# A change to a kernel

A Trainium2 kernel in raw Bass. Each change is traced through the code before it is run; then its result is given, and at the end why.

## The inputs

From the reference program:

~~~python
D_MODEL = 1024
BATCH = 1
SEQ = 256
DEPTH = 1
N_META = 16
EPS = 1e-6
D_HY = 512
HY_GROUPS = 8
HY_SHORT = 3
HY_EMB = 33
HY_BANDS = (HY_EMB - 1) // 2
HY_FFN = 64
HY_TARGET = 1e-2
HY_DECAY_HI = 0.3
HY_DECAY_LO = 1.5
D_RG = 1024
RG_HEADS = 8
RG_HEAD_DIM = D_RG // RG_HEADS
RG_CONV = 4
RG_C = 8.0
PEER_HEADS = 8
N_KEYS = 128
N_EXPERTS = N_KEYS * N_KEYS
D_KEY = 256
D_HALF = D_KEY // 2
PEER_TOPK = 16
PEER_CHUNK = 16
D_IN = 3 * D_HY + 2 * D_RG + 2 * D_MODEL
DEPTH_2 = 2
N_A = DEPTH_2 // 2
N_B = DEPTH_2 - N_A
HEAD_DIM = 64
CHUNK = 128
N_SG = 12
SG_WIDTH = N_SG * HEAD_DIM
DIL_PAIRS = ((128, 1), (512, 4), (2048, 16))
HEADS_PER_DIL = 4
N_DIL_HEADS = HEADS_PER_DIL * len(DIL_PAIRS)
DIL_Q_WIDTH = N_DIL_HEADS * HEAD_DIM
DIL_OUT_WIDTH = HEADS_PER_DIL * HEAD_DIM
N_MEM = 256
MEM_HEADS = 4
MEM_WIDTH = MEM_HEADS * HEAD_DIM
N_EXPERTS_2 = 16
N_EXPERT_GROUPS = 4
EXPERTS_PER_GROUP = N_EXPERTS_2 // N_EXPERT_GROUPS
TOP_K = 2
D_EXPERT = 1024
MOE_BLOCK = 128
def setup_inputs(seed=0):
    out = dict(first_inputs(seed))
    for name, value in second_inputs(seed + 1).items():
        if name != "x":
            out[name + "_2"] = value
    return out
def setup_inputs(seed=0):
    import zlib
    import numpy as np
    out = dict(_drawn_inputs(seed))
    spreads = {}
    factors = {'rg_gate_b': 4.338, 'sg_ln_g_2': 8.0, 'sg_ln_b_2': 8.0, 'hy_freq': 2.734}
    for name, (base, spread) in spreads.items():
        noise = np.random.default_rng([zlib.crc32(name.encode()), seed]).standard_normal(out[name].shape)
        drawn = base * np.exp(spread * noise) if base else spread * noise
        out[name] = __import__('jax').numpy.asarray(drawn.astype(out[name].dtype))
    for name, factor in factors.items():
        out[name] = (out[name] * factor).astype(out[name].dtype)
    return out
~~~

## The kernel

This version passes the check below. Parts that the changes do not touch are left out, as marked.

~~~python
import math
from contextlib import ExitStack
import numpy as np
import concourse.bass as bass
from concourse import mybir
F32 = mybir.dt.float32
U32 = mybir.dt.uint32
ALU = mybir.AluOpType
ACT = mybir.ActivationFunctionType
X_AXIS = mybir.AxisListType.X
P = 128
D = 1024
DC = D // P
T = 256
TT = T // P
NM = 16
L = T + NM
EPS = 1e-6
D_HY = 512
HT = D_HY // P
# ... lines 21 to 23 left out
RH = D_RG // P
RG_CONV = 4
RG_C = 8.0
D_IN = 3 * D_HY + 2 * D_RG + 2 * D
PROJ_TILES = D_IN // P
# ... lines 29 to 34 left out
PH = 8
NKEYS = 128
TOPK = 16
# ... lines 38 to 52 left out
ATT_SCALE = 1.0 / math.sqrt(HD)
BIG = 1e30
TWO_PI_HI = 6.28125
TWO_PI_LO = 2 * math.pi - TWO_PI_HI
# ... lines 57 to 63 stand in the diff
    COL[_name] = NCOLS
    NCOLS += _w
class Room:
    def __init__(self, total, at=0):
# ... lines 68 to 91 left out
class MemoryHeads:
    def __init__(self, K, sem, tile, xt, qt, sb, pt, stats, out, turn_banks, query_bank, score_banks, p_banks, value_bank):
        cut = K.cut
# ... lines 95 to 97 left out
        self.XT = cut(xt, P, DC, P)
# ... lines 99 to 103 left out
        self.s_mm = sem("heads_x_turned_queries_scores_p_turned_values")
        self.s_act = sem("heads_xT_qT_exps_pT")
        self.s_vec = sem("heads_max_out")
    def tensor_turn(self, pe):
        K, t = self.K, self.tile
        for n in range(2):
            for c in range(4):
                m = pe.transpose(K.bank[self.turn_banks[n]][:, c * P:(c + 1) * P], K.h_res[:, t, (4 * n + c) * P:(4 * n + c + 1) * P], K.ident)
            m.then_inc(self.s_mm, 1)
    def scalar_turned(self, act, a):
        for n in range(2):
            act.wait_ge(self.s_mm, HX_TURNED + n + 1)
            a.activation(self.XT[:, 4 * n:4 * n + 4, :], self.K.bank[self.turn_banks[n]][:, :].rearrange("p (a b) -> p a b", a=4),
                         ACT.Copy).then_inc(self.s_act, 1)
    def tensor_queries(self, te, pe):
# ... lines 119 to 125 left out
        m.then_inc(self.s_mm, 1)
    def scalar_queries(self, act, a):
        act.wait_ge(self.s_mm, HQ_MM)
        a.activation(self.QT, self.K.bank[self.query_bank][:, 0:MEM_PAIRS * P].rearrange("p (a b) -> p a b", a=MEM_PAIRS),
                     ACT.Copy).then_inc(self.s_act, 1)
    def tensor_scores(self, te, pe):
        K = self.K
        te.wait_ge(self.s_act, HQ_COPIED)
        for p in range(MEM_PAIRS):
            for j in range(2):
                r = slice(j * HD, (j + 1) * HD)
                m = pe.matmul(K.bank[self.score_banks[j]][:, p * T:(p + 1) * T], self.QT[r, p, :], K.MKT[0][r, p, :], start=True, stop=True)
                if p == MEM_PAIRS - 1:
                    m.then_inc(self.s_mm, 1)
    def vector_scores(self, ve, do, v):
        K = self.K
        do(v.memset(self.LSUM_ALL, 0.0))
        for j in range(2):
            ve.wait_ge(self.s_mm, HS_MM + j + 1)
# ... lines 145 to 147 left out
    def scalar_exps(self, act, a):
        for j in range(2):
            act.wait_ge(self.s_vec, H_MAX + j + 1)
            for p in range(MEM_PAIRS):
                a.activation(self.SB[:, j, p, :], self.SB[:, j, p, :], ACT.Exp, bias=self.NEGM[:, p, j:j + 1],
                             accum_out=self.LSUM[:, p, j:j + 1]).then_inc(self.s_act, 1)
    def tensor_p_turned(self, te, pe):
        K = self.K
        for j in range(2):
# ... lines 157 to 161 left out
            m.then_inc(self.s_mm, 1)
    def scalar_p_turned(self, act, a):
        for j in range(2):
            act.wait_ge(self.s_mm, HP_TURNED + j + 1)
            a.activation(self.PT[:, j, :, :], self.K.bank[self.p_banks[j]][:, :].rearrange("p (a b) -> p a b", a=2 * MEM_PAIRS),
                         ACT.Copy).then_inc(self.s_act, 1)
    def tensor_values(self, te, pe):
# ... lines 169 to 176 left out
        m.then_inc(self.s_mm, 1)
    def vector_values(self, ve, do, v):
        ve.wait_ge(self.s_act, HP_COPIED)
        do(v.reciprocal(self.RL_ALL, self.LSUM_ALL))
        ve.wait_ge(self.s_mm, HV_MM)
# ... lines 182 to 184 left out
def front_stage(K):
    nc, cut, bank, sem, d, ident, H = K.nc, K.cut, K.bank, K.sem, K.dram, K.ident, K.h_res
    v, a, pe = nc.vector, nc.scalar, nc.tensor
    R = TOPK
    UNITS = TT * PH
    HP = 2 * PH
    Q = 4
    QUADS = R // Q
    HALF = P // 2
    SLOTS_FIRST, SLOTS_ALL, PICKS_FIRST = 8, 12, 48
    LATE_TILES = PROJ_TILES - T_G2
    at = Room(K.cols)
    scan = at.take(4 * RH * L)
    ring = at.take(2 * DC * 512)
    early = at.take(DC * D)
    spec = at.take(DC * D)
    nT = at.take(DC * L)
    tail = at.take((PROJ_TILES - T_RG) * T)
    gatew = at.take(4 * RH * P)
    ii = at.take(RH * L)
    th = at.take(RH * L)
    COLS = cut(at.take(NCOLS), P, NCOLS)
    SM = cut(at.take(290), P, 290)
    NT = cut(nT, P, DC, L)
    RING = [cut(ring + k * DC * 512, P, DC, 512) for k in range(2)]
# ... lines 210 to 231 left out
    HCV = cut(hc, P, 3 * HT, L)
    YHY = cut(hc + HT * L, P, HT, T)
    hids = hc + 3 * HT * L
    ZT = cut(hids, HY_EMB, L)
    HID = cut(hids, P, L)
    assert hids + L <= nT
    GATEW = cut(gatew, P, 4 * RH, P)
    HYOUT = cut(gatew, P, HT, D)
    II = cut(ii, P, RH, L)
    YRG = cut(ii, P, DC, T)
    TH = cut(th, P, RH, L)
    DECAY = cut(ii, P, 2, 3, D_HY)
    RG, G1, G2 = (cut(tail + n * DC * T, P, DC, T) for n in range(3))
    W1, W2, HB = SM[0:HY_EMB, 0:64], SM[0:HY_FFN, 64:128], SM[0:HY_FFN, 128:132]
    LT = [SM[:, 140 + 16 * n:156 + 16 * n] for n in range(8)]
    LAMC, NLAMC = LT[6], LT[7]
    SS, RSTD = SM[:, 280:283], SM[:, 284:287]
    ONE = SM[:, 288:289]
    SLOT = [cut(base + n * 2 * D, P, 2 * D) for base in (ring, early, spec) for n in range(4)]
    WQ = [cut(base, P, DC, 4 * P) for base in (spec, spec + DC * 4 * P, scan, scan + DC * 4 * P)]
    XF = [cut(tail, P, D), cut(nT, P, D)]
    GF = cut(tail + D, P, D)
    S = [cut(base, P, PH, 2, NKEYS) for base in (th, tail + DC * T)]
    S_FLAT = [cut(base, P, PH * 2 * NKEYS) for base in (th, tail + DC * T)]
    DIAG = cut(nT + D, P, R, HALF)
# ... lines 257 to 263 stand in the diff
    QT = cut(mid.take(4 * P), P, 4, P)
    EQ = [cut(base, P, 2, R, R) for base in (ring + DC * 512, ii)]
    CAND = cut(mid.take(R * R), P, R * R)
    TS = cut(mid.take(2 * R), P, 2, R)
    TI = cut(mid.take(2 * R), P, 2, R).bitcast(U32)
    TIF = cut(mid.take(2 * R), P, 2, R)
    CS = cut(mid.take(R), P, R)
    CI = cut(mid.take(R), P, R).bitcast(U32)
    CJ = cut(mid.take(2 * R), P, 2, R).bitcast(U32)
    CF = cut(mid.take(2 * R), P, 2, R)
    E12 = cut(mid.take(2 * R), P, 2, R)
    late = Room(ii + RH * L, ii + D)
    DOTS, GELU, WGT = (cut(late.take(UNITS * R), P, UNITS, R) for n in range(3))
    IDX = cut(scan + DC * D, P, 4, R).bitcast(U32)
    EXPS = cut(scan + DC * D + 4 * R, P, 4, R)
    MEMT = cut(scan + KV_COLS, P, DC, T)
    WMEM = [cut(base, P, DC, MEM_W) for base in (scan + KV_COLS + DC * T, gatew)]
# ... lines 281 to 292 left out
    PSS, PMS, PROOT, NEG, FSS = few[:, 0:4], few[:, 4:6], few[:, 6:8], few[:, 8:9], few[:, 10:12]
# ... lines 294 to 297 left out
    TURN_BANKS = ((6, 7), (0, 1))
    HY_BANKS = (6, 7, 2, 3)
    US_BANKS = ((4, 5), (6, 7), (2, 3))
    QUERIES = ((0, 0, 0, 2, 4, 5), (0, 0, 2, 4, 6, 7)) + tuple(
# ... lines 302 to 309 left out
    GROUPS = [(n * Q, n * Q + Q) for n in range(UNITS * QUADS - 1)]
# ... lines 311 to 314 left out
    slot_of, landed, freed = [], [], []
# ... lines 316 to 325 left out
        for g, (qt, k, lo, hi, _, _) in enumerate(QUERIES):
            if (qt, k) == (t, h // 2) and lo <= h % 2 * 2 < hi:
                return g + 1
    def col(name, n=0):
        return COLS[:, COL[name] + n:COL[name] + n + 1]
# ... lines 331 to 339 left out
    s_mm, s_ev = sem("mix_proj_mm"), sem("mix_proj")
# ... lines 341 to 348 left out
    s_hom, s_hg, s_rom, s_mg, s_wm, s_res = (sem("mix_" + n) for n in (
        "hyout_mm", "hyout_gated", "rgout_mm", "merged", "wout_mm", "residual"))
    s_gain, s_keys = sem("peer_gains_in"), sem("peer_keys_in")
    s_wq = [sem(f"peer_wq{k}_in") for k in range(4)]
    s_ones = sem("peer_diag_ones")
    s_psq, s_pms, s_proot, s_xf, s_tr, s_xt = (sem("peer_" + n) for n in ("squares", "meansq", "root", "xn", "turned", "xT"))
    s_qm, s_q, s_sm, s_s = sem("peer_q_mm"), sem("peer_qT"), sem("peer_score_mm"), sem("peer_scores")
    s_cs, s_neg, s_ex, s_idx = sem("peer_chosen"), sem("peer_minus_top"), sem("peer_exp"), sem("peer_indices")
# ... lines 357 to 367 left out
    with nc.Block() as block:
        @block.sync
        def _(sp):
            sp.dma_start(H[:, :, :], d["x"].rearrange("(m p) n -> p m n", p=P)).then_inc(s_x, 16)
# ... lines 372 to 379 left out
            def fill(b):
                if b >= 2:
                    sp.wait_ge(s_mm, b * 4 - 4)
# ... lines 383 to 391 left out
            sp.dma_start(HYOUT, d["hy_out"][0].rearrange("p (c n) -> p c n", c=HT)).then_inc(s_hyo, 16)
# ... lines 393 to 398 left out
            sp.dma_start(GF, d["g_ffn"].partition_broadcast(P)).then_inc(s_gain, 16)
# ... lines 400 to 402 left out
            sp.wait_ge(s_ymm, HT)
# ... lines 404 to 406 left out
            sp.dma_start(KEYS, d["keysT"]).then_inc(s_keys, 16)
# ... lines 408 to 425 left out
            sp.wait_ge(s_idx, UNITS)
            sp.wait_ge(s_xf, TT)
            sp.wait_ge(s_row[slot_of[-1]], landed[-1])
            sp.dma_start(WINA, d["w_in0"].rearrange("(c p) n -> p c n", p=P)[:, :, 512:1024]).then_inc(s_win_a, 16)
            sp.wait_ge(s_xf, TT + TT)
            for n, at, lo in (("b", WIN_B, 1024), ("c", WIN_C, 0)):
                sp.dma_start(cut(at, P, DC, 512), d["w_in0"].rearrange("(c p) n -> p c n", p=P)[:, :, lo:lo + 512]).then_inc(K.s_win[n], 16)
        @block.gpsimd
        def _(pool):
            nc.gpsimd.memset(ident, 0.0).then_inc(K.s_ident, 1)
            pool.wait_ge(K.s_ident, 1)
            nc.gpsimd.affine_select(out=ident, in_=ident, compare_op=ALU.not_equal, fill=1.0, base=0,
                                    pattern=[[-1, P]], channel_multiplier=1).then_inc(K.s_ident, 1)
            pool.wait_ge(s_x, 32)
            for k in range(2):
                for c, (t0, n) in ((0, TC[0]), (2, TC[2])):
                    for dst, src in ((DECAY, "decay"), (DFT, "dft")):
                        if c == 0:
                            pool.dma_start(dst[:, k, 0:2, :], d[src][k, 0:2 * P, :].rearrange(
                                "(c p) n -> p c n", p=P)).then_inc(s_dft, 16)
                        else:
# ... lines 447 to 459 stand in the diff
                        pool.wait_ge(s_qm, LAST_WITH[(slot_of[j] - 8) // 2])
                    nc.gpsimd.indirect_dma_start(SLOT[slot_of[j]], None, d["peer_uv"],
                                                 bass.IndirectOffsetOnAxis(IDX[:, u % 4, k:k + 1], 0)).then_inc(s_row[slot_of[j]], 16)
        @block.scalar
        def _(act):
# ... lines 465 to 468 left out
            for n, (m, p, src) in enumerate(((0, P, H[:, 0, :]), (2, NM, XN[0:NM, 2, :]))):
                a.activation(SQ[0:p, :], src, ACT.Square, accum_out=SS[0:p, m:m + 1]).then_inc(s_sq, 1)
# ... lines 471 to 474 left out
            a.activation(XN[0:NM, 2, :], XN[0:NM, 2, :], ACT.Copy, scale=RSTD[0:NM, 2:3]).then_inc(s_xnm, 1)
            act.wait_ge(s_cols, 16)
            for c in range(1, DC, 2):
                act.wait_ge(s_turn, c + 1)
                a.activation(NT[:, c, :], bank[4 + c % 3][:, 0:L], ACT.Copy, scale=col("gmix", c)).then_inc(s_nTa, 1)
            def tile_out(n):
                act.wait_ge(s_mm, n + 1)
                if n < T_RG:
                    a.activation(PA[:, n, :], bank[n if n < 4 else n % 2][:, 0:L], ACT.Identity, bias=col("pbias", n)).then_inc(s_ev, 1)
                elif n < T_G1:
                    a.activation(RG[:, n - T_RG, :], bank[n % 2][:, 0:T], ACT.Identity, bias=col("pbias", n)).then_inc(s_ev, 1)
                elif n < T_G2:
                    a.activation(G1[:, n - T_G1, :], bank[n % 2][:, 0:T], ACT.Sigmoid, bias=col("pbias", n)).then_inc(s_ev, 1)
                else:
                    t, m = divmod(n - T_G2, LATE_TILES)
                    a.activation(G2[:, m, t * P:(t + 1) * P], bank[n % 2][:, 0:P], ACT.Sigmoid,
                                 bias=col("pbias", T_G2 + m)).then_inc(s_ev, 1)
# ... lines 492 to 504 left out
            for n in range(6):
                act.wait_ge(s_kfm, n + 1)
                a.activation(KSP[0:FP, n // 3, n % 3, :], bank[4 + n % 4][0:FP, :], ACT.Copy).then_inc(s_ksp, 1)
            act.wait_ge(s_lamc, 1)
            act.wait_ge(s_one, 1)
            def gates_out(dr, h):
# ... lines 511 to 513 left out
                a.activation(out, bank[2 + n % 2][:, 0:L], ACT.Sigmoid, bias=col("gbias", n)).then_inc(s_ga, 1)
            def decay_tanh(dr):
                act.wait_ge(s_ga, dr * 2 * RH + RH)
                for h in range(RH):
                    c = dr * RH + h
                    a.activation(TH[:, h, :], RR[:, c, :], ACT.Tanh, scale=LAMC[:, c:c + 1]).then_inc(s_at, 1)
# ... lines 520 to 522 left out
            def inverse_exp(dr):
                other = RR[:, (1 - dr) * RH:(2 - dr) * RH, :]
                act.wait_ge(s_inv, 2 * dr + 1)
                a.activation(other, other, ACT.Exp, scale=-1.0).then_inc(s_inv, 1)
            def decay_exp(dr):
                for h in range(RH):
                    c = dr * RH + h
                    a.activation(RR[:, c, :], RR[:, c, :], ACT.Exp, scale=NLAMC[:, c:c + 1]).then_inc(s_at, 1)
# ... lines 531 to 551 left out
            tile_out(24)
            inverse_log(1)
            tile_out(25)
            inverse_exp(1)
            tile_out(26)
            decay_exp(1)
            tile_out(27)
            mult_root(1)
            act.wait_ge(s_ev, T_G1)
            a.activation(RG, RG, ACT.Gelu_apprx_tanh).then_inc(s_sg, 1)
            for n in range(T_G1, PROJ_TILES):
                tile_out(n)
# ... lines 564 to 581 stand in the diff
                if g >= 2:
                    act.wait_ge(s_sm, g)
                a.activation(QT[:, lo:hi, :], bank[b][:, lo * P:hi * P].rearrange("p (a b) -> p a b", b=P), ACT.Copy).then_inc(s_q, 1)
# ... lines 585 to 591 stand in the diff
                a.activation((K.MV if kind else K.MKT)[layer][:, i, :], bank[4 + j % 2][:, 0:T], ACT.Copy).then_inc(s_kv, 1)
            def exps(u):
                act.wait_ge(s_cs, u + 1)
                act.wait_ge(s_zero, 1)
                a.activation(NEG, CS[:, 0:1], ACT.Copy, scale=-1.0).then_inc(s_neg, 1)
                act.wait_ge(s_neg, u + 1)
                a.activation(EXPS[:, u % 4, :], CS, ACT.Exp, bias=NEG, accum_out=SUM[:, u:u + 1]).then_inc(s_ex, 1)
            def final_squares(t):
                act.wait_ge(s_s, NQ)
                act.wait_ge(s_kvm, NM_JOBS)
                for n in range(2):
                    act.wait_ge(s_h, 2 * t + n + 1)
                    a.activation(PROD[:, n * 512:(n + 1) * 512], H[:, t, n * 512:(n + 1) * 512], ACT.Square,
                                 accum_out=PSS[:, 2 * t + n:2 * t + n + 1]).then_inc(s_psq, 1)
# ... lines 606 to 623 stand in the diff
            act.wait_ge(s_ones, 2)
            for u in range(UNITS):
                for q in range(QUADS):
                    n = u * QUADS + q
                    for g in range(n, len(GROUPS) if n == UNITS * QUADS - 1 else n + 1):
                        lo, hi = GROUPS[g]
                        ks = slice(lo - u * R, hi - u * R)
                        act.wait_ge(s_dot, hi)
                        a.activation(GELU[:, u, ks], DOTS[:, u, ks], ACT.Gelu_apprx_tanh).then_inc(s_gel, 1)
                        act.wait_ge(s_wgt, g + 1)
                        for k in range(ks.start, ks.stop):
                            if u:
                                act.wait_ge(s_pv, (u - 1) * R + k + 1)
                            a.activation(DIAG[:, k, :], DIAG1, ACT.Copy, scale=WGT[:, u, k:k + 1]).then_inc(s_diag, 1)
                    if n - 1 in SCORES_AFTER:
                        scores_out(SCORES_AFTER[n - 1])
                    if n - 1 in QUERIES_AFTER:
                        queries_out(QUERIES_AFTER[n - 1])
                    if n - 1 in MEMORY_AFTER:
                        memory_out(MEMORY_AFTER[n - 1])
                    if n == 1:
                        exps(1)
# ... lines 646 to 654 stand in the diff
                        final_squares(0)
                    if n == TILE_0_OUT + 3:
                        final_root(0)
                    if n == HEADS_FROM + 1:
# ... lines 659 to 670 left out
        def _(te):
# ... lines 672 to 675 left out
            def tile(n):
                b, q = n // 4, n % 4
                lo, w = (0, L) if n < T_RG else (NM, T)
                if n >= T_G2:
                    t, m = divmod(n - T_G2, LATE_TILES)
                    b, lo, w = T_G2 // 4 + m // 4, NM + t * P, P
                if n >= 2:
                    te.wait_ge(s_ev, n - 1)
                for c in range(DC):
                    m = pe.matmul(bank[n % 2][:, 0:w], RING[b % 2][:, c, q * P:(q + 1) * P], NT[:, c, lo:lo + w],
                                  start=(c == 0), stop=(c == DC - 1))
                m.then_inc(s_mm, 1)
            def chunk_ready(c):
                te.wait_ge(s_nTa if c % 2 else s_nT, c // 2 + 1)
            def turn_chunk(c):
# ... lines 691 to 695 left out
                pe.transpose(bank[4 + c % 3][:, NM + P:L], XN[:, 1, cs], ident).then_inc(s_turn, 1)
# ... lines 697 to 702 left out
            for c in range(DC):
# ... lines 704 to 708 left out
                for n in range(4):
                    m = pe.matmul(bank[n][:, 0:L], RING[0][:, c, n * P:(n + 1) * P], NT[:, c, :], start=(c == 0), stop=(c == DC - 1))
                    if c == DC - 1:
                        m.then_inc(s_mm, 1)
# ... lines 713 to 755 left out
            te.wait_ge(s_u, HT)
# ... lines 757 to 780 left out
            te.wait_ge(s_yhy, HT)
            te.wait_ge(s_hyo, 16)
            for o in range(DC):
                for c in range(HT):
                    m = pe.matmul(bank[HY_BANKS[o // 2]][:, (o % 2) * T:(o % 2 + 1) * T],
                                  HYOUT[:, c, o * P:(o + 1) * P], YHY[:, c, :], start=(c == 0), stop=(c == HT - 1))
                if o % 2:
                    m.then_inc(s_hom, 1)
            project(9)
            project(10)
            def rg_out(t):
                for o in range(DC):
                    for c in range(DC):
                        m = pe.matmul(bank[RG_BANKS[t][o // 4]][:, o % 4 * P:(o % 4 + 1) * P],
                                      RGOUT[:, c, o * P:(o + 1) * P], YRG[:, c, t * P:(t + 1) * P],
                                      start=(c == 0), stop=(c == DC - 1))
                    if o % 4 == 3:
                        m.then_inc(s_rom, 1)
            def w_out(t, n):
                te.wait_ge(s_mg, 2 * t + 2)
                for c in range(DC):
                    m = pe.matmul(bank[WO_BANKS[t][n]][:, :], G2[:, c, t * P:(t + 1) * P],
# ... lines 803 to 811 stand in the diff
                t, k, lo, hi, b, _ = QUERIES[g]
                te.wait_ge(s_wq[k], 16)
                te.wait_ge(s_xt, 2 * t + 2)
                if g >= 2:
                    te.wait_ge(s_q, g)
                for j in range(lo, hi):
                    for c in range(DC):
                        m = pe.matmul(bank[b][:, j * P:(j + 1) * P], WQ[k][:, c, j * P:(j + 1) * P], XT[t][:, c, :],
                                      start=(c == 0), stop=(c == DC - 1))
                m.then_inc(s_qm, 1)
            def scores(g):
                t, k, lo, hi, _, b = QUERIES[g]
                te.wait_ge(s_q, g + 1)
                if g >= 2:
                    te.wait_ge(s_s, g)
                for j in range(lo, hi):
                    m = pe.matmul(bank[b][:, j * P:(j + 1) * P], QT[:, j, :], KEYS[:, 4 * k + j, :], start=True, stop=True)
                m.then_inc(s_sm, 1)
            def memory(j):
                layer, kind, i = MEMORY[j]
                te.wait_ge(s_memw[kind], 16 * layer + (16 if kind else 32))
                if j < 2:
                    te.wait_ge(s_q, NQ)
                    te.wait_ge(s_s, NQ)
# ... lines 836 to 842 left out
            def last_sums(u, k):
                for half in range(2):
                    for j in range(2):
                        row = SLOT[slot_of[u * R + k + j]]
                        for lo in (0, HALF):
                            m = pe.matmul(bank[STRAIGHT[1][half]][lo:lo + HALF, :], DIAG[lo:lo + HALF, k + j, :],
                                          row[lo:lo + HALF, D + half * 512:D + (half + 1) * 512], start=False, stop=(j == 1))
                    m.then_inc(s_pv, 1)
            te.wait_ge(s_yrg, 2)
            te.wait_ge(s_rgo, 16)
            rg_out(0)
            te.wait_ge(s_wo, 16)
# ... lines 855 to 873 stand in the diff
            te.wait_ge(s_ev, PROJ_TILES + LATE_TILES)
            te.wait_ge(s_mg, 4)
            te.wait_ge(s_s, 2)
            for u in range(UNITS):
                t = u // PH
                if u == PH:
                    te.wait_ge(s_s, NQ)
                    te.wait_ge(s_kv, NM_JOBS)
                for k in range(0, R, 2):
                    n = u * QUADS + k // Q
                    if u * R + k == LAST:
                        keep_busy(pe, bank[6], ident, 8)
# ... lines 886 to 888 left out
                    te.wait_ge(s_diag, u * R + k + 2)
                    for half in range(2):
                        for j, banks in ((0, STRAIGHT), (1, CROSSED)):
                            row = SLOT[slot_of[u * R + k + j]]
                            for lo in (0, HALF):
                                to = HALF - lo if j else lo
                                m = pe.matmul(bank[banks[t][half]][to:to + HALF, :], DIAG[lo:lo + HALF, k + j, :],
                                              row[lo:lo + HALF, D + half * 512:D + (half + 1) * 512],
                                              start=(u % PH == 0 and k == 0),
                                              stop=(u * R + k == (PH * R - 2 if t == 0 else LAST - 2 if j else -1)))
                            if half:
                                m.then_inc(s_pv, 1)
                    if k % Q == Q - 2:
# ... lines 902 to 908 stand in the diff
                        if n in QUERIES_AFTER:
                            queries(QUERIES_AFTER[n])
                        if n in MEMORY_AFTER:
                            memory(MEMORY_AFTER[n])
                        if n == HEADS_FROM:
                            te.wait_ge(s_xf, TT + 1)
# ... lines 915 to 928 left out
        def _(ve):
# ... lines 930 to 935 left out
            v.memset(PSS, 0.0).then_inc(s_zero, 1)
            ve.wait_ge(s_x, 32)
            ve.wait_ge(s_ms, 1)
            v.tensor_tensor_reduce(XF[0], H[:, 1, :], H[:, 1, :], 1.0, 0.0, ALU.mult, ALU.add, SS[:, 1:2]).then_inc(s_sq1, 1)
# ... lines 940 to 945 left out
            for m in range(2):
                v.tensor_scalar(XN[:, m, :], H[:, m, :], RSTD[:, m:m + 1], None, ALU.mult).then_inc(s_xn, 1)
            ve.wait_ge(s_cols, 16)
            lam = COLS[:, COL["lam"]:COL["lam"] + 2 * RH]
            v.scalar_tensor_tensor(LT[0], lam, -1.0, lam, ALU.mult, ALU.min).then_inc(s_absl, 1)
# ... lines 951 to 957 left out
            for c in range(0, DC, 2):
                ve.wait_ge(s_turn, c + 1)
                v.tensor_scalar(NT[:, c, :], bank[4 + c % 3][:, 0:L], col("gmix", c), None, ALU.mult).then_inc(s_nT, 1)
# ... lines 961 to 987 left out
            for h in range(RH):
                ve.wait_ge(s_ev, h + 1)
                src = PA[:, T_RX + h, :]
                for j in range(RG_CONV):
                    if j:
                        ve.wait_ge(s_rgc, h * 8 + 2 * j)
                    for dr in range(2):
                        w = col("rgw", (dr * RG_CONV + j) * RH + h)
                        out = XC[:, dr * RH + h, :]
                        if j == 0:
                            v.tensor_scalar(out, src, w, col("rgb", dr * RH + h), ALU.mult, ALU.add).then_inc(s_rgc, 1)
# ... lines 999 to 1004 left out
            def short_conv(t):
                ve.wait_ge(s_ev, T_HY + t + 1)
                tile, out = PA[:, T_HY + t, :], HCV[:, t, :]
                v.tensor_scalar(out, tile, col("hyw", 3 * HT + t), col("hyb", t), ALU.mult, ALU.add).then_inc(s_hyc, 1)
# ... lines 1009 to 1016 left out
            ve.wait_ge(s_hyc, 6 * HT)
            for t in range(HT):
                v.tensor_tensor(HCV[:, t, :], HCV[:, t, :], HCV[:, HT + t, :], ALU.mult).then_inc(s_u, 1)
# ... lines 1020 to 1041 left out
            ve.wait_ge(s_hyc, 9 * HT)
# ... lines 1043 to 1066 left out
            ve.wait_ge(s_u, HT)
            for t in range(HT):
                ve.wait_ge(s_ymm, t // 2 * 2 + 2)
                do(v.scalar_tensor_tensor(YHY[:, t, :], HCV[:, t, NM:], col("skip", t),
                                          bank[4 + t // 2][:, (t % 2) * T:(t % 2 + 1) * T], ALU.mult, ALU.add))
                v.tensor_tensor(YHY[:, t, :], YHY[:, t, :], HCV[:, 2 * HT + t, NM:], ALU.mult).then_inc(s_yhy, 1)
# ... lines 1073 to 1083 left out
            def residual(t):
                for n in range(2):
                    ve.wait_ge(s_wm, 2 * t + n + 1)
                    o = H[:, t, n * 512:(n + 1) * 512]
                    v.tensor_tensor(o, o, bank[WO_BANKS[t][n]][:, :], ALU.add).then_inc(s_res, 1)
                ve.wait_ge(s_psq, 2 * t + 2)
# ... lines 1090 to 1094 left out
                v.scalar_tensor_tensor(XF[t], H[:, t, :], PROOT[:, t:t + 1], GF, ALU.mult, ALU.mult).then_inc(s_xf, 1)
            ve.wait_ge(s_ev, PROJ_TILES)
# ... lines 1097 to 1228 left out
class Router:
    def __init__(self, K, sem, at, layer, turn_banks, logit_bank, idle_bank, x_turned):
        cut = K.cut
        self.K, self.layer = K, layer
        self.turn_banks, self.logit_bank, self.idle_bank, self.XT = turn_banks, logit_bank, idle_bank, x_turned
# ... lines 1234 to 1240 left out
        self.s_mm, self.s_vec, self.s_xt = sem("router_products"), sem("router_weights_sums_logits_choice"), sem("router_xT_exp")
# ... lines 1242 to 1299 left out
    def scalar_exps(self, act, a):
        K = self.K
        act.wait_ge(self.s_vec, LOGITS_READ)
        for t in range(TT):
            a.activation(K.PRB[:, t, :], self.LGT[:, t, :], ACT.Exp, bias=K.NM_[:, t:t + 1],
                         accum_out=K.SUMS[:, t:t + 1]).then_inc(self.s_xt, 1)
# ... lines 1306 to 1353 left out
def gating_stage(K):
    nc, cut, bank, d, ident, H = K.nc, K.cut, K.bank, K.dram, K.ident, K.h_res
# ... lines 1356 to 1363 left out
    CHUNKS = {"a": (512, 1024), "b": (1024, 1536), "c": (0, 512)}
# ... lines 1365 to 1377 left out
    GMEAN, GSS, GRSTD = (stats[:, 48 + 4 * n:50 + 4 * n] for n in range(3))
# ... lines 1379 to 1390 left out
    XT = [cut(XT_0, P, DC, P), heads.XT]
# ... lines 1392 to 1411 left out
    s_res, s_mean, s_sq, s_var, s_root = (sem(n) for n in ("residual", "mean", "squares", "variance", "root"))
    s_zero = sem("zero")
    with nc.Block() as block:
# ... lines 1415 to 1449 left out
        def _(act):
            def leave(kind, i):
# ... lines 1452 to 1456 left out
                lo, hi = CHUNKS[kind]
                a.activation(UG[:, i, lo:hi], bank[JOB_BANKS[n]][:, :], ACT.Gelu).then_inc(s_pj, 1)
            def gate_squares(t):
                act.wait_ge(s_gmean, t + 1)
                a.activation(SCR[:, 0:SG_W], GV[:, t, :], ACT.Square, bias=GMEAN[:, t:t + 1],
                             accum_out=GSS[:, t:t + 1]).then_inc(s_gsq, 1)
# ... lines 1463 to 1642 left out
def dilated_stage(K):
    nc, cut, bank, d, ident, H = K.nc, K.cut, K.bank, K.dram, K.ident, K.h_res
# ... lines 1645 to 1664 left out
    XT = next_turned(K)
# ... lines 1666 to 1682 left out
    NEGM, LSUM, RL = (stats[:, 64 * n:64 * n + TT * HEADS].rearrange("p (t h) -> p t h", t=TT) for n in range(3))
# ... lines 1684 to 1706 left out
    s_res, s_mean, s_sq, s_var, s_root = (sem(n) for n in ("residual", "mean", "squares", "variance", "root"))
# ... lines 1708 to 1713 left out
    with nc.Block() as block:
# ... lines 1715 to 1744 left out
        def _(act):
# ... lines 1746 to 1755 left out
            def exps(p):
                for h in (2 * p, 2 * p + 1):
# ... lines 1758 to 1760 left out
                    for t in range(TT):
                        ks = keys_of(h, t)
                        act.wait_ge(s_sb, TT * n + t + 1)
                        a.activation(PB[:, h % 2, ks], SB[:, h % 2, ks], ACT.Exp, bias=NEGM[:, t, h:h + 1],
                                     accum_out=LSUM[:, t, h:h + 1]).then_inc(s_ex, 1)
            def turned(p):
                for h in (2 * p, 2 * p + 1):
                    n, there = len(blocks(h)), place(h)
                    act.wait_ge(s_tm, there + 1)
                    if there >= 2:
                        act.wait_ge(s_vm, there - 1)
                    a.activation(PT[:, h % 2, 0:n, :], bank[TURNED[h % 2]][:, 0:n * P].rearrange("p (a b) -> p a b", a=n),
                                 ACT.Copy).then_inc(s_pt, 1)
# ... lines 1774 to 1804 left out
        def _(te):
# ... lines 1806 to 1824 left out
            def scores(p):
                te.wait_ge(s_pj, job("q", p) + 1)
                for t in range(TT):
                    for h in (2 * p, 2 * p + 1):
                        r = slice(h % 2 * HD, (h % 2 + 1) * HD)
                        ks = keys_of(h, t)
                        keys = KT[r, p, 0:ks.stop - ks.start] if h < N_DH else MKT[r, p - DPAIRS, :]
                        if t == 0 and place(h) >= 2:
                            te.wait_ge(s_sc, place(h) - 1)
                        m = pe.matmul(bank[SCORES[h % 2]][:, ks], QT[r, p, t * P:(t + 1) * P], keys, start=True, stop=True)
                        if t == TT - 1:
                            m.then_inc(s_sm, 1)
            def turn(p):
                for h in (2 * p, 2 * p + 1):
                    te.wait_ge(s_ex, TT * place(h) + TT)
                    if place(h) >= 2:
                        te.wait_ge(s_pt, place(h) - 1)
                    for n in range(len(blocks(h))):
                        m = pe.transpose(bank[TURNED[h % 2]][:, n * P:(n + 1) * P], PB[:, h % 2, n * P:(n + 1) * P], ident)
                    m.then_inc(s_tm, 1)
# ... lines 1845 to 2025 left out
def moe_stage(K, layer):
    nc, cut, bank, d, ident, H = K.nc, K.cut, K.bank, K.dram, K.ident, K.h_res
# ... lines 2028 to 2042 left out
    HT = cut(at.take(DC * P), P, DC, P)
# ... lines 2044 to 2053 left out
    XT = next_turned(K)
# ... lines 2055 to 2065 left out
    s_xt = sem("next_x_turned")
# ... lines 2067 to 2092 left out
    with nc.Block() as block:
# ... lines 2094 to 2169 left out
        def _(te):
# ... lines 2171 to 2225 left out
            if not last_layer:
                for t in range(TT):
                    te.wait_ge(s_fin, t + 1)
                    for c in range(DC):
                        x = pe.transpose(bank[4 + 2 * t + c // 4][:, c % 4 * P:(c % 4 + 1) * P], H[:, t, c * P:(c + 1) * P], ident)
                        if c % 4 == 3:
                            x.then_inc(s_xt, 1)
        @block.vector
        def _(ve):
# ... lines 2235 to 2251 left out
            def after_first():
                for t in range(TT):
                    v.tensor_scalar(Y[:, t, :], H[:, t, :], ALPHA, None, ALU.mult).then_inc(s_acc, 1)
# ... lines 2255 to 2312 left out
            for t in range(TT):
                ve.wait_ge(s_root, t + 1)
                do(v.reciprocal(RSTD[:, t:t + 1], RSTD[:, t:t + 1]))
                v.scalar_tensor_tensor(H[:, t, :], CENT[:, t, :], RSTD[:, t:t + 1], LB, ALU.mult, ALU.add).then_inc(s_fin, 1)
            if not last_layer:
                ve.wait_ge(s_xt, 2 * TT)
# ... lines 2319 to 2325 left out
def build(nc, dram, out):
    with ExitStack() as ctx:
# ... lines 2328 to 2330 left out
        K.bank = [ctx.enter_context(nc.psum_tensor(f"bank{i}", [P, 512], F32)) for i in range(8)]
        K.h_res = ctx.enter_context(nc.sbuf_tensor("h_res", [P, TT, D], F32))
        K.ident = ctx.enter_context(nc.sbuf_tensor("ident", [P, P], F32))[:, :]
        K.cols = 50900
        arena = ctx.enter_context(nc.sbuf_tensor("arena", [P, K.cols], F32))
        def cut(at, p, *shape):
            n = math.prod(shape)
            ap = arena[0:p, at:at + n]
            names = "abcd"[:len(shape)]
            if len(shape) == 1:
                return ap
            return ap.rearrange(f"p ({' '.join(names)}) -> p {' '.join(names)}", **dict(zip(names, shape)))
# ... lines 2343 to 2345 left out
        K.cut, K.clear_stale = cut, clear_stale
# ... lines 2347 to 2400 left out
def kernel(**inputs):
# ... lines 2402 to 2406 left out
    def tiles(a, n=P):
        return a.reshape(-1, n).T
# ... lines 2409 to 2416 left out
    x0, x1, vv = (w_in[:, k * D_HY:(k + 1) * D_HY] for k in range(3))
    rx, rg, mg = w_in[:, s_hy:s_hy + D_RG], w_in[:, s_hy + D_RG:s_hy + 2 * D_RG], w_in[:, s_hy + 2 * D_RG:]
    def hy(a):
        return _np.concatenate([a[..., 2 * D_HY:], a[..., D_HY:2 * D_HY], a[..., :D_HY]], -1)
# ... lines 2421 to 2427 stand in the diff
        "w_in": by_partition(_np.concatenate([rx, vv, x1, x0, rg, mg], 1), 512),
        "hy_w1": g["hy_w1"][0], "hy_w2": g["hy_w2"][0],
        "hy_bf": _np.stack([g["hy_b1"][0], fr[0], g["hy_b2"][0], fr[1]], 1),
        "hy_w3b": _np.concatenate([g["hy_w3"][0], g["hy_b3"]], 0),
# ... lines 2432 to 2435 left out
    arrays.update({
        "g_ffn": g["g_ffn"][0], "g_final": g["g_final"], "wq": by_partition(g["peer_wq"][0], 4 * P),
# ... lines 2438 to 2456 left out
    dram = {k[3:]: nc.dram_tensor(k, x.shape, _mybir.dt.from_np(x.dtype), kind="ExternalInput").ap() for k, x in arrays.items()}
# ... lines 2458 to 2461 left out
~~~

## The check

Each version is built for the chip and then run in the instruction-level simulator with its race detector on. The run must end, and the outputs must be finite and agree with the reference within bounds. A version can fail by a data race, a semaphore race, a deadlock, NaN or inf, wrong values, a read of memory that it has not written, or a refusal by the build. The simulator fills memory that was never written with NaN and refuses most reads of bytes that still belong to an earlier tile.

## Change 1, to the kernel above

~~~diff
--- before.py
+++ after.py
@@ -57,7 +57,7 @@
 ROUND = 1.5 * 2.0 ** 23
 PI_IN = 3.1415925
 _widths = (("gmix", DC), ("pbias", PROJ_TILES), ("hyw", 3 * 3 * HT), ("hyb", 3 * HT), ("rgw", 2 * RG_CONV * RH),
-           ("rgb", 2 * RH), ("gbias", 4 * RH), ("lam", 2 * RH), ("skip", HT))
+           ("rgb", 2 * RH), ("gbias", 4 * RH), ("lam", 2 * RH), ("skip", HT), ("gffn", DC))
 COL = {}
 NCOLS = 0
 for _name, _w in _widths:
@@ -257,7 +257,7 @@
     KEYS = cut(gatew, P, HP, NKEYS)
     GL, PROD = cut(gatew, P, D), cut(gatew + D, P, D)
     XT = [cut(base, P, DC, P) for base in (gatew + 2 * D, tail + 2 * DC * T)]
-    JUNK = [cut(base, P, 2, 512) for base in (gatew + 2 * D, nT)]
+    JUNK = [cut(base, P, 2, 512) for base in (tail, nT)]
     SCR = cut(ii, P, D)
     assert HP * NKEYS == 2 * D and R * HALF == D
     mid = Room(gatew + 4 * RH * P, gatew + 3 * D)
@@ -447,13 +447,14 @@
                             pool.dma_start(dst[0:n, k, 2, :], d[src][k, t0:L, :]).then_inc(s_dft, 16)
             nc.gpsimd.iota(IOTA, pattern=[[1, R]], base=0, channel_multiplier=0,
                            allow_small_or_imprecise_dtypes=True).then_inc(K.s_ident, 1)
-            pool.wait_ge(s_mm, PROJ_TILES + LATE_TILES)
             for u in range(UNITS):
                 pool.wait_ge(s_idx, u + 1)
                 for k in range(R):
                     j = u * R + k
                     if freed[j] is not None:
                         pool.wait_ge(s_pv, freed[j] + 1)
+                    elif slot_of[j] in (0, 2):
+                        pool.wait_ge(s_mm, PROJ_TILES + (slot_of[j] // 2 + 1) * LATE_TILES // 2)
                     elif slot_of[j] == 4:
                         pool.wait_ge(s_rom, 4)
                     elif slot_of[j] in (8, 10):
@@ -564,18 +565,19 @@
             for lo in (0, HALF):
                 a.activation(DIAG1[lo:lo + HALF, :], ident[lo:lo + HALF, lo:lo + HALF], ACT.Copy).then_inc(s_ones, 1)
             a.activation(WARM, ONE, ACT.Sqrt)
+            def squares(t, n):
+                act.wait_ge(s_res, 2 * t + n + 1)
+                a.activation(JUNK[t][:, n, :], H[:, t, n * 512:(n + 1) * 512], ACT.Square,
+                             accum_out=PSS[:, 2 * t + n:2 * t + n + 1]).then_inc(s_psq, 1)
             def root(t):
-                for n in range(2):
-                    act.wait_ge(s_res, 2 * t + n + 1)
-                    a.activation(JUNK[t][:, n, :], H[:, t, n * 512:(n + 1) * 512], ACT.Square,
-                                 accum_out=PSS[:, 2 * t + n:2 * t + n + 1]).then_inc(s_psq, 1)
                 act.wait_ge(s_pms, t + 1)
                 a.activation(PROOT[:, t:t + 1], PMS[:, t:t + 1], ACT.Sqrt).then_inc(s_proot, 1)
-            def turned(t):
-                for n in range(2):
-                    act.wait_ge(s_tr, 2 * t + n + 1)
-                    a.activation(XT[t][:, 4 * n:4 * n + 4, :], bank[TURN_BANKS[t][n]][:, :].rearrange("p (a b) -> p a b", a=4),
-                                 ACT.Copy).then_inc(s_xt, 1)
+            def turned(t, n):
+                act.wait_ge(s_tr, 2 * t + n + 1)
+                for c in range(4 * n, 4 * n + 4):
+                    m = a.activation(XT[t][:, c, :], bank[TURN_BANKS[t][n]][:, c % 4 * P:(c % 4 + 1) * P], ACT.Copy,
+                                     scale=col("gffn", c))
+                m.then_inc(s_xt, 1)
             def queries_out(g):
                 t, k, lo, hi, b, _ = QUERIES[g]
                 act.wait_ge(s_qm, g + 1)
@@ -585,7 +587,9 @@
             def scores_out(g):
                 t, k, lo, hi, _, b = QUERIES[g]
                 act.wait_ge(s_sm, g + 1)
-                a.activation(S_FLAT[t][:, k * 512 + lo * P:k * 512 + hi * P], bank[b][:, lo * P:hi * P], ACT.Copy).then_inc(s_s, 1)
+                act.wait_ge(s_xf, t + 1)
+                a.activation(S_FLAT[t][:, k * 512 + lo * P:k * 512 + hi * P], bank[b][:, lo * P:hi * P], ACT.Copy,
+                             scale=PROOT[:, t:t + 1]).then_inc(s_s, 1)
             def memory_out(j):
                 layer, kind, i = MEMORY[j]
                 act.wait_ge(s_kvm, j + 1)
@@ -606,18 +610,21 @@
             def final_root(t):
                 act.wait_ge(s_pms, TT + t + 1)
                 a.activation(FSS[:, t:t + 1], FSS[:, t:t + 1], ACT.Sqrt).then_inc(s_proot, 1)
+            squares(0, 0)
+            turned(0, 0)
+            turned(0, 1)
+            squares(0, 1)
             root(0)
+            queries_out(0)
+            scores_out(0)
             for n in range(PROJ_TILES, PROJ_TILES + 4):
                 tile_out(n)
-            turned(0)
-            tile_out(PROJ_TILES + 4)
-            queries_out(0)
-            tile_out(PROJ_TILES + 5)
-            scores_out(0)
             queries_out(1)
-            tile_out(PROJ_TILES + 6)
+            for n in range(PROJ_TILES + 4, PROJ_TILES + 6):
+                tile_out(n)
             scores_out(1)
-            tile_out(PROJ_TILES + 7)
+            for n in range(PROJ_TILES + 6, PROJ_TILES + LATE_TILES):
+                tile_out(n)
             exps(0)
             queries_out(2)
             scores_out(2)
@@ -646,9 +653,12 @@
                     if n == 3:
                         exps(2)
                     if n == 4:
+                        for half in range(2):
+                            squares(1, half)
                         root(1)
                     if n == 6:
-                        turned(1)
+                        for half in range(2):
+                            turned(1, half)
                     if u and q == 2 and u + 2 < UNITS:
                         exps(u + 2)
                     if n == TILE_0_OUT + 2:
@@ -803,9 +813,10 @@
                                   WOUT[:, c, n * 512:(n + 1) * 512], start=(c == 0), stop=(c == DC - 1))
                 m.then_inc(s_wm, 1)
             def turn(t):
-                te.wait_ge(s_xf, t + 1)
                 for c in range(DC):
-                    m = pe.transpose(bank[TURN_BANKS[t][c // 4]][:, c % 4 * P:(c % 4 + 1) * P], XF[t][:, c * P:(c + 1) * P], ident)
+                    if c % 4 == 0:
+                        te.wait_ge(s_res, 2 * t + c // 4 + 1)
+                    m = pe.transpose(bank[TURN_BANKS[t][c // 4]][:, c % 4 * P:(c % 4 + 1) * P], H[:, t, c * P:(c + 1) * P], ident)
                     if c % 4 == 3:
                         m.then_inc(s_tr, 1)
             def queries(g):
@@ -855,19 +866,18 @@
             te.wait_ge(s_hg, 4)
             w_out(0, 0)
             w_out(0, 1)
+            turn(0)
+            queries(0)
+            te.wait_ge(s_keys, 16)
+            scores(0)
             for n in range(PROJ_TILES, PROJ_TILES + 4):
                 tile(n)
-            te.wait_ge(s_res, 2)
-            turn(0)
-            tile(PROJ_TILES + 4)
-            queries(0)
-            tile(PROJ_TILES + 5)
-            te.wait_ge(s_keys, 16)
-            scores(0)
             queries(1)
-            tile(PROJ_TILES + 6)
+            for n in range(PROJ_TILES + 4, PROJ_TILES + 6):
+                tile(n)
             scores(1)
-            tile(PROJ_TILES + 7)
+            for n in range(PROJ_TILES + 6, PROJ_TILES + LATE_TILES):
+                tile(n)
             rg_out(1)
             queries(2)
             scores(2)
@@ -902,7 +912,6 @@
                         if n in (1, 2):
                             w_out(1, n - 1)
                         if n == 5:
-                            te.wait_ge(s_res, 4)
                             turn(1)
                         if n in SCORES_AFTER:
                             scores(SCORES_AFTER[n])
@@ -2421,7 +2430,7 @@
     cols = _np.concatenate([
         tiles(g["g_mix"]), _np.zeros((P, T_G1), _np.float32), tiles(g["b_gate"]), tiles(hy(g["hy_conv_w"][0])),
         tiles(hy(g["hy_conv_b"])), tiles(g["rg_conv_w"][0]), tiles(g["rg_conv_b"]), tiles(g["rg_gate_b"]),
-        tiles(g["rg_lambda"]), tiles(g["hy_skip"])], 1)
+        tiles(g["rg_lambda"]), tiles(g["hy_skip"]), tiles(g["g_ffn"])], 1)
     fr = g["hy_freq"][0]
     arrays = {
         "x": g["x"][0], "meta": g["meta"], "cols": cols,
~~~

### Trace

1. Hunks in order.
 - `_widths` gains `("gffn", DC)`; COLS grows by 8 columns, filled on the host.
 - `JUNK[0]` moves from `gatew + 2 * D` to `tail`.
 - gpsimd: the wait for `PROJ_TILES + LATE_TILES` ahead of all gathers goes; slots 0 and 2 get their own `s_mm` waits.
 - scalar: `squares` is split from `root`; `turned` scales by `col("gffn", c)`; `scores_out` waits on `s_xf` and scales by PROOT.
 - scalar order: squares, turned, query group 0 and score group 0 now come before late tile 44.
 - tensor: `turn` transposes H after `s_res`; `turn(0)`, `queries(0)`, `scores(0)` come before the late tiles; two `s_res` waits go.

2. Columns. The printed takes are scan 8704, ring, early and spec 8192 each, nT 2176, tail 6144, gatew 4096, ii 2176, th 2176, COLS 232 then 240, SM 290. They sum to 50578 of 50900 words. Further takes may be left out; growth is 32 bytes per partition. `tiles(g["g_ffn"])` gives [128, 8] appended last, matching "gffn" as the last name. `act.wait_ge(s_cols, 16)` precedes on the scalar engine. Bytes written and named correctly.

3. Algebra. Scores are linear in x: gain is applied per channel on the turned copy (channel is the partition there), and the reciprocal root per token on the scores (token is the partition). A [P,1] scale operand is legal for an ACTIVATE. PROOT after `s_xf` is the multiplier that XF itself used, since `v.scalar_tensor_tensor(XF[t], H[:, t, :], PROOT[:, t:t + 1], GF, ...)` precedes that increment. Values hold.

4. `JUNK[0]` at tail, 1024 words, covers XF[0] and the first half of RG. GF starts at tail + 1024, so it is untouched. RG's reads feed YRG; `te.wait_ge(s_yrg, 2)` precedes `rg_out(0)`, which precedes `w_out` and `s_res`, so RG is dead by then. XF[0] is written after `ve.wait_ge(s_psq, 2 * t + 2)`, so the junk write is ordered before it.

5. Does splitting squares around turned deadlock? `squares(0,0)` needs s_res 1; `turned(0,0)` needs s_tr 1, from s_res 1; `turned(0,1)` needs s_tr 2, from s_res 2; `squares(0,1)` needs s_res 2. Vector increments s_res twice before waiting for s_psq 2. Root, s_xf, then `scores_out(0)` follow. Tensor needs s_ev 43 for tile 44, already reached; tile 49 needs s_ev 48, and the scalar engine leaves tile 47 before `queries_out(1)`. `scores(1)` needs s_q 2, behind tile 47's exit. No cycle in the printed lines.

6. Banks. `turn(0)` uses 6 and 7; HY_BANKS data there is consumed before `te.wait_ge(s_hg, 4)`. Queries(0) writes bank 4 and scores(0) bank 5 after s_xt 2, hence after s_res 2. Late tiles use only banks 0 and 1. `queries(1)` into bank 6 waits s_xt 2. WO_BANKS and RG_BANKS are left out, so their overlap with bank 6 at s_res 1 cannot be settled here.

7. `XT[1]` overlies the start of G2, which `w_out(1, 1)` reads. `turned(1, 0)` waits s_tr 3, raised by a transpose issued at n = 5, after `w_out(1, 1)` at n = 2. The Trainium skill's TensorE page states that matmuls start and complete in program order, so those reads have ended.

8. Now the gather waits. PROJ_TILES is 5632 / 128 = 44. From the host order of `w_in` (rx 8, hyena 12, rg 8, gates 16), T_RG is 20, T_G1 28, T_G2 36, LATE_TILES 8. In `tile`, `b = T_G2 // 4 + m // 4`.
 - n = 44: t = 1, m = 0, b = 9, `RING[b % 2]` is RING[1].
 - n = 47: m = 3, b = 9, RING[1] again.
 - n = 48: m = 4, b = 10, RING[0].
 - n = 51: m = 7, b = 10, RING[0].
 So RING[1] is released at s_mm 48 and RING[0] only at s_mm 52.

9. Which slots lie there? `SLOT = [cut(base + n * 2 * D, P, 2 * D) for base in (ring, ...)]`: slots 0 and 1 occupy ring + 0 to ring + 4095, exactly RING[0]; slots 2 and 3 occupy RING[1]. The new wait is `PROJ_TILES + (slot_of[j] // 2 + 1) * LATE_TILES // 2`. For slot 0 it is 44 + 1 * 8 // 2 = 48. For slot 2 it is 44 + 2 * 8 // 2 = 52. The two halves are swapped: slot 0 may be overwritten once tile 47 ends, while tiles 48 to 51 still read RING[0].

10. Could `pool.wait_ge(s_idx, u + 1)` order it anyway? Unit 0's indices need score group 0, since head 0 takes j 0 and 1 and `QUERIES[0]` has lo 0, hi 2. `scores(0)` and `scores_out(0)` now precede tile 44 on both engines, so s_s 1 carries nothing about tile 51. `exps(0)` on the scalar engine follows tile 51, but it waits on the vector's choice and writes EXPS, not IDX. The vector lines between choice and index are left out; a wait there on s_ev 52 would close the hole.

11. Evidence on the vector's order: `EQ = [cut(base, P, 2, R, R) for base in (ring + DC * 512, ii)]`. One scratch copy is placed in RING[1], the other over ii, where YRG lives until `rg_out(1)` has read it. That placement suggests the first unit is routed before `rg_out(1)`, hence before the second merge that needs s_rom 4. In the old order score group 0 came after tile 49, so RING[1] was free. Now it comes before tile 44, so an EQ[0] write with no further wait would also race with tiles 44 to 47. This second hazard rests on an unseen use, but it supports an early s_idx 1.

12. Can other gather waits save slot 0? `freed[j]` is None at a slot's first use, so the `elif` is the only other wait. Slots 0 and 2 as gates for pairs imply ascending first use, with slot 0 leading. The wait at 52 for slot 2 comes later on the same queue and does not hold back slots 0 and 1.

13. Weighing. The hang, space and algebra checks found no certain fault. The wrong half of the ring is released at 48: gathers into slots 0 and 1 are unordered with the weight reads of tiles 48 to 51, and EQ[0] may clash with tiles 44 to 47. A race detector would be expected to report this before wrong numbers appear. The remaining doubt is the unseen vector order before s_idx 1. The forecast is a data race in the ring.

Verdict before the run: it fails with a data race (chance of passing: 10 in 100).

### Result

The version failed with a data race.

~~~text
RaceCondition: Single-core race (core 0)
WRITE(arena) without proper synchronization with prior op READ(arena) which is PE instruction #655, but this WRITE is only synchronized with PE instructions through #654.
Prior Instruction I-3164 :  PE Matmult wait:S[mix_proj]>=43 out=[dt.float32@bank0_set:[[512, 128], [1, 128]]] in=[dt.float32@arena_set+33424:[[50900, 128], [1, 128]], dt.float32@arena_set+12800:[[50900, 128], [1, 128]]] start_tensor_calc=True stop_tensor_calc=False tile_size=(128, 128) tile_position=(0, 0) 
Current Instruction I-5452 : DVE TensorTensor wait:S[peer_route_step]>=19 out=[dt.float32@arena_set+12800:[[50900, 128], [1, 512]]] in=[dt.float32@arena_set+45600:[[50900, 128], [1, 32], [0, 16]], dt.float32@arena_set+50642:[[50900, 128], [0, 2], [0, 16], [1, 16]]] op=AluOpType.is_equal  update:S[peer_route_step]++1
~~~

## Trying a fix

Step 11 found it: DVE writes EQ[0] at 8704 + 4096 = 12800 while PE #655, tile 44 (mix_proj 43), reads RING[1]. A repair must raise `s_s` 1 after tile 47; leaving `scores_out(0)` later does so. Step 9's swapped `s_mm` counts are mended too.

~~~diff
--- before.py
+++ after.py
@@ -455,5 +455,5 @@
                         pool.wait_ge(s_pv, freed[j] + 1)
                     elif slot_of[j] in (0, 2):
-                        pool.wait_ge(s_mm, PROJ_TILES + (slot_of[j] // 2 + 1) * LATE_TILES // 2)
+                        pool.wait_ge(s_mm, PROJ_TILES + (2 - slot_of[j] // 2) * LATE_TILES // 2)
                     elif slot_of[j] == 4:
                         pool.wait_ge(s_rom, 4)
@@ -617,7 +617,7 @@
             root(0)
             queries_out(0)
-            scores_out(0)
             for n in range(PROJ_TILES, PROJ_TILES + 4):
                 tile_out(n)
+            scores_out(0)
             queries_out(1)
             for n in range(PROJ_TILES + 4, PROJ_TILES + 6):
~~~

The scalar engine passes `s_mm` 48 before `scores_out(0)`, so the vector's wait on `s_s` carries all RING[1] reads. Slot 0 now waits for 52 and slot 2 for 48. Tiles 44 to 47 need no `s_s`, so no cycle appears. The remaining risk is a hidden clash in the left-out bank lists, where `turn` now starts after one `s_res`; a pass is more likely than not. Chance of passing: 72 in 100.

The patched version passed the check.

The run confirms that the patched version passes, though not on a chip. Moving `scores_out(0)` orders the `EQ[0]` write after tiles 44 to 47, which cures the fault. The vector's wait on `s_s` stands in left-out lines, but the message supports it: the write was ordered after PE #654, which on the tensor queue is the last matmul of `scores(0)`, just before tile 44. "A repair must raise `s_s` 1 after tile 47" is too strong: a vector wait for `s_mm` 48 before the write, or a place for `EQ[0]` that no pending read uses, would also order or avoid it. Score group 0 no longer leaves before tile 44, but it still leaves before tile 48, where the passing kernel had it after tile 49; the gather hunk was not tested alone.

## Why change 1 failed

The rule comes from the message: one engine's write must be synchronized with another engine's earlier read of the same bytes. In the passing kernel `scores(0)` and `scores_out(0)` followed tile 49, so the score signal also covered the last reads of `RING[1]`. The change put both before tile 44.

The Trainium skill's overview calls unsynced access to the same memory a real hazard. Whether the routing steps before this write would let tile 44 finish first on a chip is not run.

The trace in hindsight. The forecast of a data race in the ring was right, but its leading cause was not the reported one: steps 8 to 10 and 12 put the swapped gather waits first. Step 11 named the reported pair only as a supporting hazard. Its early routing order was a guess from placement, and the message confirms the `EQ[0]` part.

Step 12's first-use order rested on left-out lines. Slots 0 and 1 released at 48 while tiles 48 to 51 read `RING[0]` is likely a second fault; no run showed it. The patched version waits for 52 at slot 0 and 48 at slot 2. If slot 0 leads on the queue, its wait already holds back slot 2. The runs leave open whether a later vector wait before `s_idx` would have covered the swapped counts.

To carry over. When work is moved ahead of other readers on one queue, list every scratch buffer written by the consumers of its signal, and check whether that signal used to cover the reads that now come later.
